# A change to a kernel

A Trainium2 kernel in raw Bass. Each change is traced through the code before it is run; then its result is given, and at the end why.

## The inputs

From the reference program:

~~~python
D_MODEL = 1024
BATCH = 1
SEQ = 256
DEPTH = 2
DEC_BATCH = 8
DEC_SEQ = 8
PAST_LEN = 1024
PAGE_SIZE = 128
H_A = 4
DK_A = 64
DV_A = 128
RET_CHUNK = 128
H_B = 4
DH_B = 64
DIL_PATTERNS = ((128, 1), (512, 4), (2048, 16))
WIN_MAX = 2048
H_C = 4
DQK_C = 32
DV_C = 64
H_X = 4
DH_X = D_MODEL // H_X
N_MEM = 256
D_FF = 2816
N_BUCKETS = 32
MAX_DISTANCE = 128
BLOCK = 128
ROPE_BASE = 10000.0
LN_EPS = 1e-5
RMS_EPS = 1e-6
NEG_INF = -1e30
DEEPNORM_ALPHA = (2 * DEPTH) ** 0.25
DEEPNORM_BETA = (8 * DEPTH) ** -0.25
IN_SPLITS = (H_A * DK_A, H_A * DK_A, H_A * DV_A, H_A * DV_A, H_B * DH_B, H_B * DH_B, H_B * DH_B, H_C * 2 * DQK_C, H_C * 2 * DQK_C, H_C * DV_C)
D_IN = sum(IN_SPLITS)
D_MIX = H_A * DV_A + H_B * DH_B + H_C * DV_C
kernel_name = "hybrid_ret_dilated_diff_step"
~~~

The reference program's inputs, by name, type and shape:

~~~text
x_prompt: float32 [1, 256, 1024]
x_sample: float32 [8, 8, 1024]
mem_prompt: float32 [1, 256, 1024]
cache_diff_k: float32 [80, 2, 128, 4, 64]
cache_diff_v: float32 [80, 2, 128, 4, 64]
cache_win_k: float32 [8, 2, 1024, 4, 64]
cache_win_v: float32 [8, 2, 1024, 4, 64]
state_ret: float32 [8, 2, 4, 64, 128]
cache_mem_k: float32 [8, 2, 256, 4, 256]
cache_mem_v: float32 [8, 2, 256, 4, 256]
page_table: int32 [8, 8]
w_in: float32 [2, 1024, 3072]
w_out: float32 [2, 1024, 1024]
diff_lambda: float32 [2, 4, 32]
diff_subln_g: float32 [2, 64]
rel_bias: float32 [32, 8]
w_xq: float32 [2, 1024, 1024]
w_xk: float32 [2, 1024, 1024]
w_xv: float32 [2, 1024, 1024]
w_xo: float32 [2, 1024, 1024]
ffn1_in: float32 [2, 1024, 5632]
ffn1_out: float32 [2, 2816, 1024]
ffn2_in: float32 [2, 1024, 5632]
ffn2_out: float32 [2, 2816, 1024]
ln_g: float32 [2, 4, 1024]
ln_b: float32 [2, 4, 1024]
~~~

## The kernel

This version passes the check below. Parts that the changes do not touch are left out, as marked.

~~~python
import math
from contextlib import ExitStack
import numpy as np
import concourse.bass as bass
from concourse import mybir
F32 = mybir.dt.float32
F32R = mybir.dt.float32r
I32 = mybir.dt.int32
ALU = mybir.AluOpType
ACT = mybir.ActivationFunctionType
AX = mybir.AxisListType
P = 128
D = 1024
KD = D // P
SEQ, DB, DT = 256, 8, 8
NS = DB * DT
T = SEQ + NS
L = 2
PAST, PAGE = 1024, 128
NPG = PAST // PAGE
F = 2816
NF = F // P
HX = 4
NH = 2 * HX
NBUCKET = 32
WK = 768
OFF = PAST + DT - 1
NU = 1288
ALPHA = (2 * L) ** 0.25
LN_EPS, RMS_EPS = 1e-5, 1e-6
NEG = -1e30
LOW = -3.0e38
XSCALE = 256.0 ** -0.5
RING = 4
SEGMENTS = [("w16", 22), ("w11", 16), ("w16", 32), ("w16", 22), ("w11", 16)]
SLOTS = sum(n for _, n in SEGMENTS)
POS_FFN1, POS_MIX, POS_FFN2 = 0, 38, 70
FFN_SLOTS = NF + 2 * KD
assert SLOTS % RING == 0
MIXER = [(k, i) for k in ("diff_dec", "win_dec", "win_pro", "diff_pro") for i in range(4)]
CROSS = [(k, i) for k in ("cross_dec", "cross_pro") for i in range(4)]
ITEMS = MIXER + CROSS
NI = len(ITEMS)
BATCHES = [3 if k == "diff_dec" else 1 for k, _ in ITEMS]
BEFORE = [sum(BATCHES[:i]) for i in range(NI)]
NB = sum(BATCHES)
DVE_STEPS = 79
CHUNK_DECAY = [float(np.float32(np.exp(DT * np.log1p(-2.0 ** (-5.0 - h))))) for h in range(HX)]
class Signal:
    def __init__(self, sem, per_layer, first=0):
        self.sem, self.per_layer, self.first = sem, per_layer, first
    def upto(self, layer, n):
        return layer * self.per_layer + (self.first + n)
def view(ap, dims):
    ap = ap[:]
    return bass.AP(ap.tensor, ap.offset, [list(ap.ap[0])] + [list(d) for d in dims])
def build(nc, a, o):
    ctx = ExitStack()
    with ctx:
        def sb(name, shape, dt=F32):
            return ctx.enter_context(nc.sbuf_tensor(name, shape, dt))
        def sem(name):
            return ctx.enter_context(nc.semaphore(name))
        def signal(name, per_layer, first=0):
            return Signal(sem(name), per_layer, first)
# ... lines 66 to 68 left out
        xT_at = nc.sbuf_base
        xT = sb("xT", [P, KD, T])
        yT = sb("yT", [P, KD, T])
        tok = sb("tok", [P, 3, 1024])
        hid_at = nc.sbuf_base
# ... lines 74 to 81 left out
        s_pro = sb("s_pro", [64, HX, P])
        bias_pro = sb("bias_pro", [P, NH, 256])
        bias_dd = sb("bias_dd", [P, PAST])
        bias_dn = sb("bias_dn", [P, 4, NS])
        bias_wd = sb("bias_wd", [64, WK])
        bias_wn = sb("bias_wn", [64, 4, NS])
        decay = sb("decay", [P, HX, 256])
        decay_s = sb("decay_s", [NS, HX, NS])
        qdec = sb("qdec", [P, HX, 4, NS])
        kmask = sb("kmask", [NS, HX, DB])
        kdec = sb("kdec", [P, 2, HX])
        cos = sb("cos", [P, 3, 32])
        sin = sb("sin", [P, 3, 32])
        ident = sb("ident", [P, P])
        heads_d = sb("heads_d", [P, 256])
        heads_w = sb("heads_w", [64, 256])
        token_d = sb("token_d", [P, 4, NS])
        token_w = sb("token_w", [64, 4, NS])
        gate = sb("gate", [P, 2, T])
        params = sb("params", [P, L, 130])
        cur = sb("cur", [P, 130])
        subg = sb("subg", [P, L, 64])
# ... lines 104 to 108 left out
        lnst = sb("lnst", [P, 3, 3])
        pt = sb("pt", [1, DB * NPG], I32)
        ps = ctx.enter_context(nc.psum_tensor("ps", [P, 8, 512], F32))
        def part(name, shape, at):
            return nc.alloc_sbuf_tensor_at(name, shape, F32R, offset=at)
        w_high = part("w_high", [P, 2, 2048], cache_at)
        w_low = part("w_low", [P, 2, 2048], cache_at + 2 * 2048 * 4)
        x_high = part("x_high", [P, KD, T], s_dec_at)
        x_low = part("x_low", [P, KD, T], xT_at)
        h_high = part("h_high", [P, NF, T], hid_at)
        h_low = part("h_low", [P, NF, T], fm_at)
        hflat = hid[:, :, :].rearrange("p a b -> p (a b)")
        def tmat(r0, r1, g, c, n):
            return hflat[r0:r1, 2048 * g + c:2048 * g + c + n]
# ... lines 123 to 139 left out
        kx = fm[:, :, :].rearrange("p a b -> p (a b)")[0:NS, 0:2048].rearrange("p (h g d) -> p h g d", h=HX, g=DB)
        sq = fm[:, :, :].rearrange("p a b -> p (a b)")[:, 0:768]
        own_d = [hflat[:, 6144 + 256 * n:6400 + 256 * n] for n in range(3)] + [gate[:, 0, 0:256]]
        own_w = [tflat[0:64, 2304 + 256 * n:2560 + 256 * n] for n in range(3)] + [gate[0:64, 1, 0:256]]
        qxT = fm[:, :, 0:256]
        onehot = hflat[0:NBUCKET, 0:NU]
        counts = hflat[0:NH, 1288:1288 + NU]
        brow = hflat[0:NH, 2576:2576 + NU]
        hank_d = hflat[0:32, 3864:3864 + 1032]
        hank_w = hflat[0:32, 4896:4896 + 1032]
        rel = hflat[0:NBUCKET, 5928:5936]
        selJ = hflat[:, 5936:6064]
        sel_d = hflat[0:32, 6064:6192]
        sel_w = hflat[0:32, 6192:6256]
        mask_d = hflat[:, 6256:6288].rearrange("p (g b) -> p g b", g=4)
        mask_w = hflat[0:64, 6288:6320].rearrange("p (g b) -> p g b", g=4)
        lamv = hflat[:, 6320:6320 + 256].rearrange("p (l v d) -> p l v d", l=L, v=4)
        lamt = hflat[:, 6576:6576 + 128]
        lconst = hflat[:, 6704:6704 + 8]
        hank = tflat[:, 0:2048].rearrange("p (h c) -> p h c", h=NH)
        w_ready = [signal(f"w_ready{i}", 16 * SLOTS // RING) for i in range(RING)]
        w_used = signal("w_used", SLOTS, RING)
        k_ready = [signal(f"k_ready{i}", 16 * (4 * NPG + 8)) for i in range(2)]
        v_ready = [signal(f"v_ready{i}", 16 * (4 * NPG + 8)) for i in range(2)]
        const_in = sem("const_in")
        hank_in = sem("hank_in")
        brow_out = sem("brow_out")
        set_pe, set_act, set_dve = sem("set_pe"), sem("set_act"), sem("set_dve")
        dve_step = signal("dve_step", DVE_STEPS)
        own_set = sem("own_set")
        cur_done = signal("cur_done", 1)
        a_psum = signal("a_psum", 2 * NF)
        silu_done = signal("silu_done", 2 * NF)
        hi_w = signal("hi_w", 2 * FFN_SLOTS)
        lo_w = signal("lo_w", 2 * FFN_SLOTS)
        hi_x = signal("hi_x", 8, 4)
        lo_x = signal("lo_x", 8)
        prod_done = signal("prod_done", 2 * NF)
        hi_h = signal("hi_h", 2 * NF)
        gate_done = signal("gate_done", 2 * NF, 2)
        out_psum = signal("out_psum", 8)
        res_done = signal("res_done", 32)
        tok_psum = signal("tok_psum", 8)
        var_done = signal("var_done", 4)
        sd_done = signal("sd_done", 4)
        par_done = signal("par_done", 4)
        norm_dve = signal("norm_dve", 4)
        norm_act = signal("norm_act", 4)
        xt_psum = signal("xt_psum", 32)
# ... lines 189 to 194 left out
        tm_dve = signal("tm_dve", 9)
# ... lines 196 to 219 left out
        y_done = signal("y_done", 1)
        y_psum = signal("y_psum", 6)
        y_act = signal("y_act", 6)
        mem_in = signal("mem_in", 16)
        mk_psum = signal("mk_psum", 4)
        mk_act = signal("mk_act", 8)
        mv_psum = signal("mv_psum", 2)
        mv_dve = signal("mv_dve", 4)
        qx_psum = signal("qx_psum", 4)
        qx_act = signal("qx_act", 8)
        qc_zero = signal("qc_zero", 1)
        out_prj = signal("out_prj", 32)
        out_st = signal("out_st", 32)
        out_mem = signal("out_mem", 32)
        out_x = sem("out_x")
        def banks(b, r0, r1, n):
            return view(ps[r0:r1, b, 0:1], [[1, n]])
        def layer_of(ap, l):
            return ap[bass.ds(l, 1)].rearrange("a p c -> (a p) c")
        passed = {e: sem(f"passed_{e}") for e in ("sp", "pe", "dve")}
        def wait_apart(eng, name, awaited, value):
            eng.wait_ge(awaited, value)
            eng.sem_inc(passed[name], 1)
        block = ctx.enter_context(nc.Block())
        CONSTS = [(xT[:], "x"), (decay[:], "decay"), (decay_s[:], "decay_s"), (qdec[:], "qdec"),
                  (kmask[:], "kmask"), (kdec[:], "kdec"), (cos[:], "cos"), (sin[:], "sin"), (ident[:], "ident"),
                  (onehot, "onehot"), (counts, "counts"), (rel, "rel_bias"), (selJ, "selJ"), (sel_d, "sel_d"),
                  (sel_w, "sel_w"), (mask_d, "mask_d"), (mask_w, "mask_w"), (lconst, "lconst"),
                  (heads_d[:], "heads_d"), (heads_w[:], "heads_w"), (token_d[:], "token_d"), (token_w[:], "token_w"),
                  (pt[:], "page_table"), (params[:, :, 0:128], "ln")]
        @block.sync
        def _(sp):
            for dst, name in CONSTS:
                sp.dma_start(dst, a[name]).then_inc(const_in, 16)
            for dst, name, n in ((lamv, "diff_lambda", L * 128), (subg, "diff_subln_g", L * 64)):
                sp.dma_start(view(dst, [[1, n]]), bass.AP(a[name].tensor, 0, [[0, P], [1, n]])).then_inc(const_in, 16)
            sp.wait_ge(set_dve, 1)
            sp.dma_start(a["brow"], brow).then_inc(brow_out, 16)
            sp.wait_ge(brow_out, 16)
            for h in range(NH):
                src = bass.AP(a["brow"].tensor, h * NU + OFF - 255, [[1, P], [1, 256]])
                sp.dma_start(hank[:, h, :], src).then_inc(hank_in, 16)
            for h in range(HX):
                for dst, h0 in ((hank_w, 0), (hank_d, HX)):
                    src = bass.AP(a["brow"].tensor, (h0 + h) * NU, [[1, DT], [1, 1032]])
                    sp.dma_start(dst[DT * h:DT * h + DT, :], src).then_inc(hank_in, 16)
            sp.wait_ge(const_in, 16 * (len(CONSTS) + 2))
            with sp.Fori(0, L) as l:
                def page_numbers(g):
                    return [nc.values_load_multi_w_load_instructions(
                        pt[0:1, bass.ds(g * (2 * NPG) + b2 * NPG, NPG)], [mybir.EngineType.SP],
                        min_val=0, max_val=a["dk"].shape[0] - 1,
                        skip_runtime_bounds_check_because="a page table holds numbers of pages of its cache")[1]
                        for b2 in range(2)]
                def pages(numbers, what, ready, slot0):
                    for b2 in range(2):
                        for pg in range(NPG):
                            src = a[what][bass.ds(numbers[b2][pg], 1), bass.ds(l, 1)].rearrange("a b p c -> (a b p) c")
                            sp.dma_start(cache[:, slot0 + b2, 256 * pg:256 * pg + 256], src).then_inc(ready[b2].sem, 16)
                def diff_keys(numbers, before):
                    if before:
                        wait_apart(sp, "sp", s_psum.sem, s_psum.upto(l, before))
                    pages(numbers, "dk", k_ready, 0)
                def diff_values(numbers, before):
                    if before:
                        wait_apart(sp, "sp", o_psum.sem, o_psum.upto(l, before))
                    pages(numbers, "dv", v_ready, 2)
                def pair(name, used, before, g, ready, slot0, n):
                    sp.wait_ge(used.sem, used.upto(l, before) + g)
                    for b2 in range(2):
                        src = a[name][bass.ds(l, 1), bass.ds(g * 2 + b2, 1)].rearrange("a b p c -> (a b p) c")
                        sp.dma_start(cache[:, slot0 + b2, 0:n], src).then_inc(ready[b2].sem, 16)
                def win_keys(g):
                    pair("wk", s_psum, 4, g, k_ready, 0, 2 * WK)
                def win_values(g):
                    pair("wv", o_psum, 4, g, v_ready, 2, 2 * WK)
                def cross_keys(g, before):
                    pair("ck", s_psum, before, g, k_ready, 0, 2048)
                def cross_values(g, before):
                    pair("cv", o_psum, before, g, v_ready, 2, 2048)
                def outputs_of_projections():
                    sp.wait_ge(fm_done.sem, fm_done.upto(l, 8))
                    sp.wait_ge(tm_dve.sem, tm_dve.upto(l, 9))
                    sp.dma_start(o["fm"][bass.ds(l, 1)].rearrange("a p c t -> (a p) c t"),
                                 view(fm[:, 2, 0:1], [[4 * T, 2], [1, 2 * T]])).then_inc(out_prj.sem, 16)
                    sp.dma_start(o["tm"][bass.ds(l, 1)].rearrange("a p g c -> (a p) g c"),
                                 view(tmat(0, P, 0, 1536, 1), [[2048, 3], [1, 512]])).then_inc(out_prj.sem, 16)
                numbers = [page_numbers(0)]
                wait_apart(sp, "sp", w_used.sem, w_used.upto(l, POS_FFN1 + FFN_SLOTS))
# ... lines 309 to 326 left out
                wait_apart(sp, "sp", st_act.sem, st_act.upto(l, 1))
# ... lines 328 to 332 left out
                sp.dma_start(memT, a["memT"]).then_inc(mem_in.sem, 16)
                cross_keys(1, len(MIXER))
                with sp.Fori(2, 4) as g:
                    cross_keys(g, len(MIXER))
                    cross_values(g - 1, len(MIXER))
                cross_values(3, len(MIXER))
                sp.wait_ge(mk_act.sem, mk_act.upto(l, 8))
                sp.dma_start(layer_of(o["mk"], l), view(mkT, [[1, 2048]])).then_inc(out_mem.sem, 16)
# ... lines 341 to 343 left out
            sp.wait_ge(x_dve.sem, x_dve.upto(L - 1, 16))
            sp.dma_start(o["x"], xT[:]).then_inc(out_x, 16)
            sp.wait_ge(out_prj.sem, out_prj.upto(L - 1, 32))
            sp.wait_ge(out_mem.sem, out_mem.upto(L - 1, 32))
# ... lines 348 to 350 left out
        def _(pool):
            with pool.Fori(0, L) as l:
                def load(name, r, at, idx):
                    n = a[name].shape[2]
                    pool.wait_ge(w_used.sem, w_used.upto(l, 1 - RING) + at)
                    pool.dma_start(ring[:, r, 0:n],
                                   a[name][bass.ds(l * (a[name].shape[0] // L) + idx, 1)].rearrange("a p c -> (a p) c")
                                   ).then_inc(w_ready[r].sem, 16)
                pos, index = 0, {"w16": 0, "w11": 0}
                for name, count in SEGMENTS:
                    whole = count // RING * RING
                    with pool.Fori(0, whole // RING) as turn:
                        i = turn * RING
                        for j in range(RING):
                            load(name, (pos + j) % RING, i + (pos + j), i + (index[name] + j))
                    for j in range(whole, count):
                        load(name, (pos + j) % RING, pos + j, index[name] + j)
                    pos += count
                    index[name] += count
        @block.tensor
        def _(pe):
            mm = nc.tensor.matmul
            def tr(out, in_):
                return nc.tensor.transpose(out, in_, ident[0:in_.shape[0], 0:in_.shape[0]])
            pe.sem_inc(w_used.sem, RING)
            pe.wait_ge(const_in, 16 * (len(CONSTS) + 2))
            for i in range(3):
                w = min(512, NU - 512 * i)
                last = mm(ps[0:NH, i, 0:w], rel, onehot[:, 512 * i:512 * i + w], start=True, stop=True)
            last.then_inc(set_pe, 1)
            pe.wait_ge(hank_in, 16 * (NH + 2 * HX))
            for h in range(NH):
                last = mm(ps[:, 3 + h // 2, 256 * (h % 2):256 * (h % 2) + 256], selJ, hank[:, h, :],
                          start=True, stop=True)
            last.then_inc(set_pe, 1)
            mm(ps[:, 0, :], sel_d, hank_d[:, 0:512], start=True, stop=True)
            mm(ps[:, 1, :], sel_d, hank_d[:, 512:1024], start=True, stop=True)
            mm(ps[:, 2, 0:DT], sel_d, hank_d[:, 1024:1032], start=True, stop=True).then_inc(set_pe, 1)
            pe.wait_ge(set_dve, 4)
            mm(ps[0:64, 0, 0:256], sel_w, hank_w[:, 0:512].rearrange("p (a c) -> p a c", c=16)[:, :, 0:8],
               start=True, stop=True)
            mm(ps[0:64, 1, :], sel_w, hank_w[:, 512:1024], start=True, stop=True)
            mm(ps[0:64, 2, 0:DT], sel_w, hank_w[:, 1024:1032], start=True, stop=True).then_inc(set_pe, 1)
            pe.wait_ge(set_dve, 5)
            with pe.Fori(0, L) as l:
                def slot(pos, add=0):
                    r = w_ready[pos % RING]
                    pe.wait_ge(r.sem, r.upto(l, 16 * (pos // RING + 1)) + add)
                    return ring[:, pos % RING, :]
                def x_ready(u):
                    pe.wait_ge(x_dve.sem, x_dve.upto(l, 4 * u))
                    wait_apart(pe, "pe", x_act.sem, x_act.upto(l, 4 * u))
                def split_product(out, r, tile, high, low, first, last):
                    w = slice(tile * P, (tile + 1) * P)
                    mm(out, w_high[:, r, w], high, start=first, stop=False)
                    mm(out, w_high[:, r, w], low, start=False, stop=False)
                    return mm(out, w_low[:, r, w], high, start=False, stop=last)
                def ffn_in(u):
                    wait_apart(pe, "pe", lo_x.sem, lo_x.upto(l, 4 * (u + 1)))
                    def chunk(j, i):
                        pe.wait_ge(lo_w.sem, lo_w.upto(l, FFN_SLOTS * u + j + 1) + i)
                        pe.wait_ge(gate_done.sem, gate_done.upto(l, NF * u + j - 1) + i)
                        for half, done in ((0, a_psum), (1, w_used)):
                            for k in range(KD):
                                last = split_product(ps[:, 2 * (j % 2) + half, 0:T], j % 2, half * KD + k,
                                                     x_high[:, k, :], x_low[:, k, :], k == 0, k == KD - 1)
                            last.then_inc(done.sem, 1)
                    whole = NF // RING * RING
# ... lines 419 to 425 left out
                def back_to_tokens(u, m):
                    pe.wait_ge(res_done.sem, res_done.upto(l, 8 * u + m + 1))
                    for g in range(3):
                        w = min(P, T - P * g)
                        last = tr(ps[0:w, 2 + 2 * g + m // 4, P * (m % 4):P * (m % 4) + P], yT[:, m, P * g:P * g + w])
                    if m % 4 == 3:
                        last.then_inc(tok_psum.sem, 1)
                def project_ffn(u, f):
# ... lines 434 to 445 left out
                    back_to_tokens(u, KD - 1)
                def chunks(pos0, src, n, free, even):
                    for m in range(KD):
                        if m % 2 == 0:
                            w = slot(pos0 + m // 2)
                        free(m)
                        for k in range(KD):
                            last = mm(ps[:, m % 2, 0:n], w[:, ((m % 2) * KD + k) * P:((m % 2) * KD + k + 1) * P],
                                      src[:, k, :], start=(k == 0), stop=(k == KD - 1))
                        last.then_inc((w_used if m % 2 else even).sem, 1)
                        yield m
                def project(u, pos0):
                    def free(m):
                        if m >= 2:
                            pe.wait_ge(res_done.sem, res_done.upto(l, 8 * u + m - 1))
                    for m in chunks(pos0, xT, T, free, out_psum):
                        if m:
                            back_to_tokens(u, m - 1)
                    back_to_tokens(u, KD - 1)
                def back_to_features(u):
                    pe.wait_ge(norm_dve.sem, norm_dve.upto(l, u + 1))
                    pe.wait_ge(norm_act.sem, norm_act.upto(l, u + 1))
                    for m in range(KD):
                        if m >= 2:
                            x = x_dve if m % 2 else x_act
                            pe.wait_ge(x.sem, x.upto(l, 4 * u + m // 2))
                        for g in range(3):
                            w = min(P, T - P * g)
                            last = tr(ps[:, m % 2, P * g:P * g + w], tok[0:w, g, P * m:P * m + P])
                        last.then_inc(xt_psum.sem, 1)
                def projections():
                    def free(m):
                        if m >= 2:
                            pe.wait_ge(fm_done.sem, fm_done.upto(l, m - 1))
                    for _ in chunks(POS_MIX, xT, T, free, fm_psum):
                        pass
                    for n in range(4):
                        for g in range(3):
# ... lines 484 to 491 left out
                            for k in range(KD):
                                if g == 0 and k % 4 == 0:
                                    slot(POS_MIX + 4 + 2 * n + k // 4)
                                last = mm(ps[0:w, 2 + i % 2, :], xT[:, k, P * g:P * g + w],
                                          ring[:, (POS_MIX + 4 + 2 * n + k // 4) % RING, 512 * (k % 4):512 * (k % 4) + 512],
                                          start=(k == 0), stop=(k == KD - 1))
# ... lines 498 to 503 left out
                    def free(m):
                        if m >= 2:
                            pe.wait_ge(mk_act.sem, mk_act.upto(l, m - 1))
# ... lines 507 to 525 left out
                def cache_in(ready, s, b2):
                    r = ready[b2]
                    pe.wait_ge(r.sem, r.upto(l, 16 * (NPG * min(s + 1, 4) + max(s - 3, 0))))
# ... lines 529 to 647 left out
                def attention(first, end):
                    scores(first, first)
                    for i in range(first, end):
                        if i + 1 < end:
                            scores(i + 1, first)
                        transposes(i, first)
                        values(i, first)
                def retention():
                    pe.wait_ge(o_done.sem, o_done.upto(l, len(MIXER)))
                    for b, at in ((0, 0), (1, 256)):
                        for c in range(2):
# ... lines 659 to 661 left out
                    for h in range(HX):
                        for r in (0, 64):
                            last = mm(ps[r:r + 64, 2, 64 * h:64 * h + 64], tmat(0, NS, 2, 64 * h, 64), ident[0:NS, 0:NS],
                                      start=True, stop=True)
                    last.then_inc(rt_psum.sem, 1)
                    for h in range(HX):
                        last = mm(ps[0:64, 3, 64 * h:64 * h + 64], tmat(0, NS, 2, 256 + 64 * h, 64), ident[0:NS, 0:NS],
                                  start=True, stop=True)
                    last.then_inc(rt_psum.sem, 1)
                    pe.wait_ge(rt_act.sem, rt_act.upto(l, 2))
                    def head_scores(h):
                        r = 64 * (h % 2)
                        q, k = qTp[r:r + 64, h // 2, :], kTp[r:r + 64, h // 2, :]
                        if h >= 2:
                            pe.wait_ge(ra_done.sem, ra_done.upto(l, h - 1))
                        mm(ps[:, 4 + h % 2, 0:256], k[:, 0:128], q, start=True, stop=True)
                        mm(ps[:, 4 + h % 2, 256:384], k[:, 128:256], q[:, 128:256], start=True, stop=True)\
                            .then_inc(ra_psum.sem, 1)
# ... lines 680 to 740 left out
                pe.wait_ge(q_built.sem, q_built.upto(l, 1))
                attention(0, len(MIXER))
                retention()
                project(1, POS_MIX + 12)
                memory()
                back_to_features(1)
                x_ready(2)
                def free(m):
                    if m >= 2:
                        pe.wait_ge(qx_act.sem, qx_act.upto(l, m - 1))
                for _ in chunks(POS_MIX + 24, xT, T, free, qx_psum):
                    pass
                pe.wait_ge(qx_act.sem, qx_act.upto(l, 8))
                attention(len(MIXER), NI)
                pe.wait_ge(o_done.sem, o_done.upto(l, NI))
                project(2, POS_MIX + 28)
                back_to_features(2)
                ffn_in(1)
                project_ffn(3, 1)
                back_to_features(3)
        @block.scalar
        def _(act):
            fn = nc.scalar.activation
            act.sem_inc(x_act.sem, 1)
            act.wait_ge(set_dve, 2)
            fn(small[:, 4:8], small[:, 0:4], ACT.Exp).then_inc(set_act, 1)
            act.wait_ge(const_in, 16 * (len(CONSTS) + 2))
            fn(x_high[:], xT[:], ACT.Copy).then_inc(hi_x.sem, 4)
            with act.Fori(0, L) as l:
                def high_weights(f, s, add=0):
                    pos = (POS_FFN1, POS_FFN2)[f] + s
                    n = 2048 if s < NF else 11 * P
                    r = w_ready[pos % RING]
                    act.wait_ge(r.sem, r.upto(l, 16 * (pos // RING + 1)) + 4 * add)
                    if s >= 2:
                        act.wait_ge(w_used.sem, w_used.upto(l, pos - 1) + add)
                    fn(w_high[:, pos % 2, 0:n], ring[:, pos % RING, 0:n], ACT.Copy).then_inc(hi_w.sem, 1)
                high_weights(0, 0)
                high_weights(0, 1)
                act.wait_ge(cur_done.sem, cur_done.upto(l, 1))
                def ffn_gate(u):
                    def chunk(j, i):
                        act.wait_ge(a_psum.sem, a_psum.upto(l, NF * u + j + 1) + i)
                        fn(gate[:, j % 2, :], ps[:, 2 * (j % 2), 0:T], ACT.Silu).then_inc(silu_done.sem, 1)
                        high_weights(u, j + 2, i)
                    whole = NF // RING * RING
                    with act.Fori(0, whole // RING) as turn:
                        i = turn * RING
                        for j in range(RING):
                            chunk(j, i)
                    for j in range(whole, NF):
                        chunk(j, 0)
                    for s in range(NF + 2, FFN_SLOTS):
                        high_weights(u, s)
                def high_x(u, pair):
                    act.wait_ge(x_act.sem, x_act.upto(l, 4 * u + pair + 1))
                    act.wait_ge(x_dve.sem, x_dve.upto(l, 4 * u + pair + 1))
                    c = slice(2 * pair, 2 * pair + 2)
                    fn(x_high[:, c, :], xT[:, c, :], ACT.Copy).then_inc(hi_x.sem, 1)
                def norm(u, fill=None):
                    act.wait_ge(var_done.sem, var_done.upto(l, u + 1))
                    fn(lnst[:, :, 1], lnst[:, :, 0], ACT.Sqrt).then_inc(sd_done.sem, 1)
                    act.wait_ge(par_done.sem, par_done.upto(l, u + 1))
                    fn(tok[:, 1, :], banks(4, 0, P, 1024), ACT.Identity, bias=lnst[:, 1, 2:3],
                       scale=lnst[:, 1, 1:2]).then_inc(norm_act.sem, 1)
                    if fill:
# ... lines 807 to 809 left out
                    for m in range(0, KD, 2):
                        act.wait_ge(xt_psum.sem, xt_psum.upto(l, 8 * u + m + 1))
                        fn(xT[:, m, :], ps[:, 0, 0:T], ACT.Identity, bias=cur[:, 64 + 8 * u + m:65 + 8 * u + m], scale=cur[:, 8 * u + m:8 * u + m + 1]
                           ).then_inc(x_act.sem, 1)
                        if u >= 2 and m:
# ... lines 815 to 817 left out
                def mk_copies():
                    for m in range(KD):
                        if m % 2:
                            act.wait_ge(w_used.sem, w_used.upto(l, POS_MIX + 16 + m // 2 + 1))
                        else:
                            act.wait_ge(mk_psum.sem, mk_psum.upto(l, m // 2 + 1))
                        fn(mkT[:, m, :], ps[:, m % 2, 0:256], ACT.Copy).then_inc(mk_act.sem, 1)
                def exponentials(i):
                    kind, n = ITEMS[i]
# ... lines 827 to 832 left out
                    for j, (r0, r1, at, w) in enumerate(parts):
                        cross = kind[:5] == "cross"
                        src = banks(b0, r0, r1, 512)[:, at:at + w] if cross else p[r0:r1, at:at + w]
                        last = fn(p[r0:r1, at:at + w], src, ACT.Exp, bias=st[r0:r1, 4 + j:5 + j],
                                  scale=XSCALE if cross else 1.0, accum_out=st[r0:r1, 8 + j:9 + j])
                    last.then_inc(e_done.sem, 1)
                def copies(i):
                    kind, n = ITEMS[i]
                    t = pT[i % 2]
                    for b in range(BATCHES[i]):
                        act.wait_ge(t_psum.sem, t_psum.upto(l, BEFORE[i] + b + 1))
                        if kind == "diff_dec":
                            last = (fn(t[:, 512 * b:512 * b + 512], ps[:, 6, :], ACT.Copy) if b < 2 else
                                    fn(t[0:NS, 1024:1152], ps[0:NS, 6, 0:P], ACT.Copy))
                        elif kind == "win_dec":
                            fn(t[:, 0:384], ps[:, 6, 0:384], ACT.Copy)
                            last = fn(t[0:NS, 384:448], ps[0:NS, 6, 384:448], ACT.Copy)
                        else:
                            w = {"cross_dec": 128, "cross_pro": 512}.get(kind, 384)
                            last = fn(t[:, 0:w], ps[:, 6, 0:w], ACT.Copy)
                        last.then_inc(t_done.sem, 1)
                def attention(first, end):
                    exponentials(first)
                    for i in range(first, end):
                        copies(i)
                        if i + 1 < end:
                            exponentials(i + 1)
                ffn_gate(0)
                norm(0)
                for m in range(8):
# ... lines 863 to 866 left out
                    scale = {0: 64 ** -0.5, 2: 32 ** -0.5}.get(m // 2, 1.0)
                    fn(fm[:, m, :], ps[:, m % 2, 0:T], ACT.Copy, scale=scale).then_inc(fm_done.sem, 1)
                for g in range(3):
                    if g < 2:
# ... lines 871 to 873 left out
                    w = min(P, T - P * g)
                    fn(tmat(0, w, g, 1024, 512), ps[0:w, 2 + (6 + g) % 2, :], ACT.Silu).then_inc(tm_act.sem, 1)
                attention(0, len(MIXER))
                for b, dst, scale in ((0, qTp, 1.0), (1, kTp, 0.125)):
                    act.wait_ge(rt_psum.sem, rt_psum.upto(l, b + 1))
                    fn(view(dst, [[1, 512]]), ps[:, b, :], ACT.Copy, scale=scale).then_inc(rt_act.sem, 1)
                for g, bank in ((0, 6), (1, 7), (2, 3)):
                    act.wait_ge(ro_psum.sem, ro_psum.upto(l, 1 if g < 2 else 2))
                    w = min(P, T - P * g)
                    for h in range(HX):
                        last = fn(ytok[0:w, g, P * h:P * h + P], ps[0:w, bank, P * h:P * h + P], ACT.Square,
                                  accum_out=small[0:w, 12 + 4 * g + h:13 + 4 * g + h])
                last.then_inc(rsq_done.sem, 1)
                act.wait_ge(st_psum.sem, st_psum.upto(l, 1))
                fn(view(s_pro, [[1, 512]]), ps[0:64, 0, :], ACT.Copy).then_inc(st_act.sem, 1)
                act.wait_ge(rss_done.sem, rss_done.upto(l, 1))
                fn(small[:, 24:48], small[:, 0:24], ACT.Sqrt).then_inc(rsd_done.sem, 1)
                for i, c in enumerate((0, 1, 2, 3, 6, 7)):
                    act.wait_ge(y_psum.sem, y_psum.upto(l, i + 1))
                    fn(xT[:, c, :], ps[:, i % 2, 0:T], ACT.Copy).then_inc(y_act.sem, 1)
                norm(1, mk_copies)
                act.wait_ge(qc_zero.sem, qc_zero.upto(l, 1))
                for m in range(KD):
                    if m % 2:
                        act.wait_ge(w_used.sem, w_used.upto(l, POS_MIX + 24 + m // 2 + 1))
                    else:
                        act.wait_ge(qx_psum.sem, qx_psum.upto(l, m // 2 + 1))
                    fn(qxT[:, m, :], ps[:, m % 2, 0:SEQ], ACT.Copy)
                    fn(qc[:, m, :, DT * (m // 2):DT * (m // 2) + DT],
                       ps[:, m % 2, SEQ:T].rearrange("p (b t) -> p b t", b=DB), ACT.Copy).then_inc(qx_act.sem, 1)
                attention(len(MIXER), NI)
                high_weights(1, 0)
                high_weights(1, 1)
                norm(2)
                ffn_gate(1)
                norm(3)
        @block.vector
        def _(dve):
            V = nc.vector
            dve.sem_inc(x_dve.sem, 1)
            dve.sem_inc(gate_done.sem, 2)
            own = [0]
            def own_step(ins):
                own[0] += 1
                ins.then_inc(own_set, 1)
                dve.wait_ge(own_set, own[0])
            V.memset(qd[:], 0.0)
            V.memset(qw[:], 0.0)
            V.memset(small[:], 1.0)
            V.memset(lnst[:], 1.0)
            V.memset(tok[:, 2, :], 0.0)
            V.memset(mean_var[:], 1.0)
            dve.wait_ge(const_in, 16 * (len(CONSTS) + 2))
            V.tensor_scalar(yT[:], xT[:], ALPHA, None, ALU.mult)
            dve.wait_ge(set_pe, 1)
            V.tensor_tensor(brow, banks(0, 0, NH, NU), counts, ALU.add).then_inc(set_dve, 1)
            lv = lamv[:, :, :, :]
            own_step(V.tensor_tensor(lamt.rearrange("p (l v d) -> p l v d", l=L, v=2), lv[:, :, 0::2, :], lv[:, :, 1::2, :],
                                     ALU.mult))
            V.tensor_reduce(small[:, 0:4], lamt.rearrange("p (a d) -> p a d", d=32), AX.X, ALU.add).then_inc(set_dve, 1)
            dve.wait_ge(set_pe, 2)
            V.tensor_copy(view(bias_pro[:, 0, 0:1], [[1, 2048]]), banks(3, 0, P, 2048)).then_inc(set_dve, 1)
            dve.wait_ge(set_pe, 3)
            V.tensor_copy(bias_dd[:], banks(0, 0, P, PAST))
            V.tensor_tensor(view(bias_dn[:, 0, 0:1], [[DT, 32], [1, DT]]), view(ps[:, 2, 0:1], [[0, 32], [1, DT]]),
                            view(mask_d[:, 0, 0:1], [[1, 32], [0, DT]]), ALU.add).then_inc(set_dve, 1)
            dve.wait_ge(set_pe, 4)
            V.tensor_copy(bias_wd[:, 0:256], ps[0:64, 0, 0:256])
            V.tensor_copy(bias_wd[:, 256:768], ps[0:64, 1, :])
            V.tensor_tensor(view(bias_wn[:, 0, 0:1], [[DT, 32], [1, DT]]), view(ps[0:64, 2, 0:1], [[0, 32], [1, DT]]),
                            view(mask_w[:, 0, 0:1], [[1, 32], [0, DT]]), ALU.add).then_inc(set_dve, 1)
            dve.wait_ge(set_act, 1)
            for i in range(L):
                own_step(V.tensor_tensor(params[:, i, 128:129], small[:, 5 + 2 * i:6 + 2 * i], small[:, 4 + 2 * i:5 + 2 * i],
                                         ALU.subtract))
                own_step(V.tensor_tensor(params[:, i, 128:129], params[:, i, 128:129], lconst[:, i:i + 1], ALU.subtract))
                V.scalar_tensor_tensor(params[:, i, 129:130], lconst[:, 5:6], params[:, i, 128:129], lconst[:, 4:5],
                                       ALU.mult, ALU.add)
                own_step(V.tensor_scalar(subg[:, i, :], subg[:, i, :], lconst[:, 2 + i:3 + i], None, ALU.mult))
            with dve.Fori(0, L) as l:
                step = [0]
                def link(ins, alone=False):
                    step[0] += 1
                    ins.then_inc(dve_step.sem, 1)
                    if alone:
                        wait_apart(dve, "dve", dve_step.sem, dve_step.upto(l, step[0]))
                    else:
                        dve.wait_ge(dve_step.sem, dve_step.upto(l, step[0]))
                V.tensor_copy(cur[:], params[:, bass.ds(l, 1), :].rearrange("p a c -> p (a c)"))
                V.tensor_copy(curg[:], subg[:, bass.ds(l, 1), :].rearrange("p a c -> p (a c)")).then_inc(cur_done.sem, 1)
                wait_apart(dve, "dve", cur_done.sem, cur_done.upto(l, 1))
                neglam, sign = cur[:, 128:129], cur[:, 129:130]
                def low_weights(f, s, add=0):
                    pos = (POS_FFN1, POS_FFN2)[f] + s
                    n = 2048 if s < NF else 11 * P
                    dve.wait_ge(hi_w.sem, hi_w.upto(l, FFN_SLOTS * f + s + 1) + add)
                    V.tensor_tensor(w_low[:, pos % 2, 0:n], ring[:, pos % RING, 0:n],
                                    w_high[:, pos % 2, 0:n].bitcast(F32), ALU.subtract).then_inc(lo_w.sem, 1)
                def low_x(f, pair):
                    dve.wait_ge(hi_x.sem, hi_x.upto(l, 4 * (f - 1) + pair + 1))
                    c = slice(2 * pair, 2 * pair + 2)
                    V.tensor_tensor(x_low[:, c, :], xT[:, c, :], x_high[:, c, :].bitcast(F32), ALU.subtract)\
                        .then_inc(lo_x.sem, 1)
                def ffn_gate(u, pos0):
                    def chunk(j, i):
                        dve.wait_ge(silu_done.sem, silu_done.upto(l, NF * u + j + 1) + i)
                        dve.wait_ge(w_used.sem, w_used.upto(l, pos0 + j + 1) + i)
                        h, c = gate[:, j % 2:j % 2 + 1, :], bass.ds(i + j, 1)
                        V.tensor_tensor(h, h, ps[:, 2 * (j % 2) + 1:2 * (j % 2) + 2, 0:T], ALU.mult).then_inc(prod_done.sem, 1)
                        dve.wait_ge(prod_done.sem, prod_done.upto(l, NF * u + j + 1) + i)
                        V.tensor_copy(h_high[:, c, :], h).then_inc(hi_h.sem, 1)
                        dve.wait_ge(hi_h.sem, hi_h.upto(l, NF * u + j + 1) + i)
                        V.tensor_tensor(h_low[:, c, :], h, h_high[:, c, :].bitcast(F32), ALU.subtract)\
                            .then_inc(gate_done.sem, 1)
                        low_weights(u, j + 2, i)
# ... lines 989 to 995 left out
                def statistics(half):
                    for g in range(3):
                        w = min(P, T - P * g)
                        last = V.bn_stats(bn[0:w, g, half, :], ps[0:w, 2 + 2 * g + half, :])
                    return last
                def norm(u, scale, ready, fill=None, after=None):
                    for m in range(KD):
                        ready(m)
                        V.scalar_tensor_tensor(yT[:, m, :], ps[:, m % 2, 0:T], scale, yT[:, m, :], ALU.mult, ALU.add)\
                            .then_inc(res_done.sem, 1)
                        if after:
# ... lines 1007 to 1028 left out
                    for m in range(1, KD, 2):
                        dve.wait_ge(xt_psum.sem, xt_psum.upto(l, 8 * u + m + 1))
                        V.tensor_scalar(xT[:, m, :], ps[:, 1, 0:T], cur[:, 8 * u + m:8 * u + m + 1],
                                        cur[:, 64 + 8 * u + m:65 + 8 * u + m], ALU.mult, ALU.add).then_inc(x_dve.sem, 1)
                        if m > 1:
                            residual(u, m // 2 - 1)
                    residual(u, 3)
                def residual(u, pair):
                    dve.wait_ge(x_dve.sem, x_dve.upto(l, 4 * u + pair + 1))
                    dve.wait_ge(x_act.sem, x_act.upto(l, 4 * u + pair + 1))
                    c = slice(2 * pair, 2 * pair + 2)
                    V.tensor_scalar(yT[:, c, :], xT[:, c, :], ALPHA, None, ALU.mult)
                    if u == 2:
                        low_x(1, pair)
                def ffn_out(f):
                    def ready(m):
                        if m < KD - 1:
                            low_weights(f, NF + 2 * m + 2)
                        dve.wait_ge(w_used.sem, w_used.upto(l, (POS_FFN1, POS_FFN2)[f] + NF + 2 * m + 2))
                    def after(m):
                        if m < KD - 1:
                            low_weights(f, NF + 2 * m + 3)
                    return ready, after
                def square_out(u, pos0):
                    def ready(m):
                        if m % 2:
                            dve.wait_ge(w_used.sem, w_used.upto(l, pos0 + m // 2 + 1))
                        else:
                            dve.wait_ge(out_psum.sem, out_psum.upto(l, 4 * (u - 1) + m // 2 + 1))
                    return ready
                def token_major(n):
                    for g in range(3):
                        if g < 2:
                            dve.wait_ge(tm_psum.sem, tm_psum.upto(l, 2 * n + g + 1))
                        else:
                            dve.wait_ge(w_used.sem, w_used.upto(l, POS_MIX + 4 + 2 * n + 2))
                        w = min(P, T - P * g)
                        V.tensor_copy(tmat(0, w, g, 512 * n, 512), ps[0:w, 2 + (3 * n + g) % 2, :]).then_inc(tm_dve.sem, 1)
                def rotate():
                    dve.wait_ge(tm_dve.sem, tm_dve.upto(l, 3))
                    def bc(t, g):
                        return view(t[:, g, 0:1], [[0, 8], [1, 32]])
                    def half(g, i):
                        return view(tmat(0, P, g, 32 * i, 1), [[64, 8], [1, 32]])
                    for g in range(3):
                        for i, (x, t) in enumerate(((0, cos), (1, sin), (0, sin), (1, cos))):
                            last = V.tensor_tensor(rp[i][:, g, :, :], half(g, x), bc(t, g), ALU.mult)
                    link(last)
# ... lines 1077 to 1094 left out
                def maxima(i):
# ... lines 1096 to 1099 left out
                    else:
                        dve.wait_ge(s_psum.sem, s_psum.upto(l, i + 1))
                    def add_max(r1, at, w, src, bias, j):
                        return V.tensor_tensor_reduce(out=p[0:r1, at:at + w], in0=src, in1=bias, scale=1.0, scalar=LOW,
                                                      op0=ALU.add, op1=ALU.max, accum_out=st[0:r1, j:j + 1])
# ... lines 1105 to 1164 left out
                def attention(first, end):
                    maxima(first)
                    normalise(first)
                    for i in range(first, end):
                        if i + 1 < end:
                            maxima(i + 1)
                        outputs(i)
                        if i + 1 < end:
                            normalise(i + 1)
                def retention():
# ... lines 1175 to 1178 left out
                    V.tensor_tensor(kx[:, :, :, :], view(tmat(0, NS, 2, 256, 1), [[64, HX], [0, DB], [1, 64]]),
                                    view(kmask[:, 0, 0:1], [[DB, HX], [1, DB], [0, 64]]), ALU.mult).then_inc(k_decayed.sem, 1)
                    dve.wait_ge(rt_psum.sem, rt_psum.upto(l, 3))
                    V.tensor_copy(view(qTs, [[1, 256]]), ps[0:64, 2, 0:256])
# ... lines 1183 to 1223 left out
                def mv_copies():
                    for n in range(2):
                        for g in range(2):
                            if g == 0:
                                dve.wait_ge(mv_psum.sem, mv_psum.upto(l, n + 1))
                            else:
                                dve.wait_ge(w_used.sem, w_used.upto(l, POS_MIX + 20 + 2 * n + 2))
                            V.tensor_copy(mvt[:, g, 512 * n:512 * n + 512], ps[:, g, :]).then_inc(mv_dve.sem, 1)
# ... lines 1232 to 1260 left out
    sel_d, sel_w = np.zeros((32, P), f), np.zeros((32, 64), f)
# ... lines 1262 to 1293 left out
    rel = i[None] - j[:, None]
    c["decay"] = np.where(rel[:, None] >= 0, np.exp(lg[None, :, None] * np.maximum(rel, 0)[:, None]), 0).astype(f)
    s = np.arange(NS)
    rel = s[None] - s[:, None]
# ... lines 1298 to 1321 left out
def kernel(**inputs):
# ... lines 1323 to 1326 left out
    def rows_of_features(t):
        return t.T.reshape(KD, P, -1).transpose(1, 0, 2)
# ... lines 1329 to 1333 left out
    ln = [x[k].reshape(L, 4, KD, P).transpose(3, 0, 1, 2).reshape(P, L, 32) for k in ("ln_g", "ln_b")]
    a["ln"] = np.concatenate([ln[0], np.zeros_like(ln[0]), ln[1], np.zeros_like(ln[1])], 2)
    def stationary(w, cols):
        w = w[:, cols]
        n = w.shape[1] // P
        return w.reshape(KD, P, n, P).transpose(1, 2, 0, 3).reshape(P, n // 2, 2048).transpose(1, 0, 2)
    def moving(w, cols):
        w = w[:, cols]
        n = w.shape[1] // 512
        return w.reshape(2, 4, P, n, 512).transpose(3, 0, 2, 1, 4).reshape(2 * n, P, 2048)
    def gate_value(w):
        return w.reshape(KD, P, 2, NF, P).transpose(3, 1, 2, 0, 4).reshape(NF, P, 2048)
    def down(w):
        return w.reshape(2, 11, P, KD, P).transpose(3, 0, 2, 1, 4).reshape(16, P, 1408)
# ... lines 1348 to 1368 left out
    ins = {k: nc.dram_tensor(f"in_{k}", v.shape, mybir.dt.from_np(v.dtype), kind="ExternalInput").ap()
           for k, v in a.items()}
    ins["brow"] = nc.dram_tensor("bias_rows", [NH, NU], F32, kind="Internal").ap()
    shapes = {"x": [P, KD, T], "fm": [L, P, 2, 2 * T], "tm": [L, P, 3, 512], "s_pro": [L, 64, 512],
              "s_dec": [L, P, 2048], "mk": [L, P, 2048], "mv": [L, P, 2048]}
    outs = {k: nc.dram_tensor(f"out_{k}", s, F32, kind="ExternalOutput").ap() for k, s in shapes.items()}
# ... lines 1375 to 1381 left out
    def prompt(t):
        return t[None, :, :SEQ].reshape(1, L, SEQ, HX, 64)
    def decode(t):
        return t[:, SEQ:].reshape(L, DB, DT, HX, 64).transpose(1, 0, 2, 3, 4)
# ... lines 1386 to 1393 left out
~~~

## The check

Each version is built for the chip and then run in the instruction-level simulator with its race detector on. The run must end, and the outputs must be finite and agree with the reference within bounds. A version can fail by a data race, a semaphore race, a deadlock, NaN or inf, wrong values, a read of memory that it has not written, or a refusal by the build. The simulator fills memory that was never written with NaN and refuses most reads of bytes that still belong to an earlier tile. The race detector takes semaphore waits and drains, with what follows from them, as order. Queue order serves between TensorE's matmuls and transposes, except in the row-tile case below; on another engine it does not order a compute instruction's write after an earlier compute instruction's read, whatever the distance. It also counts as data races, when nothing orders them, two engines on one PSUM bank and 32-partition quadrant, reads included; two matmuls from different row tiles of one tiling mode into one bank and quadrant; and two Pool instructions in which different Q7 cores both read or both write the same 16 partitions, the cores being counted from each operand's start partition. A wait on an engine's compute instruction covers its earlier compute instructions. Most reads of SBUF or PSUM bytes last written under another tensor's name are refused, padding included.

## Change 1, to the kernel above

~~~diff
--- before.py
+++ after.py
@@ -161,6 +161,9 @@
         w_used = signal("w_used", SLOTS, RING)
         k_ready = [signal(f"k_ready{i}", 16 * (4 * NPG + 8)) for i in range(2)]
         v_ready = [signal(f"v_ready{i}", 16 * (4 * NPG + 8)) for i in range(2)]
+        bias_in = sem("bias_in")
+        x_in = sem("x_in")
+        small_in = sem("small_in")
         const_in = sem("const_in")
         hank_in = sem("hank_in")
         brow_out = sem("brow_out")
@@ -241,29 +244,32 @@
             eng.wait_ge(awaited, value)
             eng.sem_inc(passed[name], 1)
         block = ctx.enter_context(nc.Block())
-        CONSTS = [(xT[:], "x"), (decay[:], "decay"), (decay_s[:], "decay_s"), (qdec[:], "qdec"),
-                  (kmask[:], "kmask"), (kdec[:], "kdec"), (cos[:], "cos"), (sin[:], "sin"), (ident[:], "ident"),
-                  (onehot, "onehot"), (counts, "counts"), (rel, "rel_bias"), (selJ, "selJ"), (sel_d, "sel_d"),
-                  (sel_w, "sel_w"), (mask_d, "mask_d"), (mask_w, "mask_w"), (lconst, "lconst"),
+        BIAS = [(rel, "rel_bias"), (onehot, "onehot"), (counts, "counts")]
+        SMALL = [(selJ, "selJ"), (sel_d, "sel_d"), (sel_w, "sel_w"), (mask_d, "mask_d"), (mask_w, "mask_w"),
+                 (lconst, "lconst"), (ident[:], "ident"), (params[:, :, 0:128], "ln")]
+        CONSTS = [(decay[:], "decay"), (decay_s[:], "decay_s"), (qdec[:], "qdec"),
+                  (kmask[:], "kmask"), (kdec[:], "kdec"), (cos[:], "cos"), (sin[:], "sin"),
                   (heads_d[:], "heads_d"), (heads_w[:], "heads_w"), (token_d[:], "token_d"), (token_w[:], "token_w"),
-                  (pt[:], "page_table"), (params[:, :, 0:128], "ln")]
+                  (pt[:], "page_table")]
         @block.sync
         def _(sp):
-            for dst, name in CONSTS:
-                sp.dma_start(dst, a[name]).then_inc(const_in, 16)
+            for dst, name in BIAS:
+                sp.dma_start(dst, a[name]).then_inc(bias_in, 16)
+            sp.dma_start(xT[:], a["x"]).then_inc(x_in, 16)
             for dst, name, n in ((lamv, "diff_lambda", L * 128), (subg, "diff_subln_g", L * 64)):
-                sp.dma_start(view(dst, [[1, n]]), bass.AP(a[name].tensor, 0, [[0, P], [1, n]])).then_inc(const_in, 16)
+                sp.dma_start(view(dst, [[1, n]]), bass.AP(a[name].tensor, 0, [[0, P], [1, n]])).then_inc(small_in, 16)
+            for dst, name in SMALL:
+                sp.dma_start(dst, a[name]).then_inc(small_in, 16)
             sp.wait_ge(set_dve, 1)
             sp.dma_start(a["brow"], brow).then_inc(brow_out, 16)
             sp.wait_ge(brow_out, 16)
-            for h in range(NH):
-                src = bass.AP(a["brow"].tensor, h * NU + OFF - 255, [[1, P], [1, 256]])
-                sp.dma_start(hank[:, h, :], src).then_inc(hank_in, 16)
-            for h in range(HX):
-                for dst, h0 in ((hank_w, 0), (hank_d, HX)):
-                    src = bass.AP(a["brow"].tensor, (h0 + h) * NU, [[1, DT], [1, 1032]])
-                    sp.dma_start(dst[DT * h:DT * h + DT, :], src).then_inc(hank_in, 16)
-            sp.wait_ge(const_in, 16 * (len(CONSTS) + 2))
+            sp.dma_start(hank[:, :, :], bass.AP(a["brow"].tensor, OFF - 255, [[1, P], [NU, NH], [1, 256]])).then_inc(hank_in, 16)
+            for dst, h0 in ((hank_d, HX), (hank_w, 0)):
+                src = bass.AP(a["brow"].tensor, h0 * NU, [[NU, HX], [1, DT], [1, 1032]])
+                sp.dma_start(dst, src).then_inc(hank_in, 16)
+            for dst, name in CONSTS:
+                sp.dma_start(dst, a[name]).then_inc(const_in, 16)
+            sp.wait_ge(const_in, 16 * len(CONSTS))
             with sp.Fori(0, L) as l:
                 def page_numbers(g):
                     return [nc.values_load_multi_w_load_instructions(
@@ -373,12 +379,13 @@
             def tr(out, in_):
                 return nc.tensor.transpose(out, in_, ident[0:in_.shape[0], 0:in_.shape[0]])
             pe.sem_inc(w_used.sem, RING)
-            pe.wait_ge(const_in, 16 * (len(CONSTS) + 2))
+            pe.wait_ge(bias_in, 16 * len(BIAS))
             for i in range(3):
                 w = min(512, NU - 512 * i)
                 last = mm(ps[0:NH, i, 0:w], rel, onehot[:, 512 * i:512 * i + w], start=True, stop=True)
             last.then_inc(set_pe, 1)
-            pe.wait_ge(hank_in, 16 * (NH + 2 * HX))
+            pe.wait_ge(small_in, 16 * (len(SMALL) + 2))
+            pe.wait_ge(hank_in, 16 * 3)
             for h in range(NH):
                 last = mm(ps[:, 3 + h // 2, 256 * (h % 2):256 * (h % 2) + 256], selJ, hank[:, h, :],
                           start=True, stop=True)
@@ -762,10 +769,10 @@
         def _(act):
             fn = nc.scalar.activation
             act.sem_inc(x_act.sem, 1)
+            act.wait_ge(x_in, 16)
+            fn(x_high[:], xT[:], ACT.Copy).then_inc(hi_x.sem, 4)
             act.wait_ge(set_dve, 2)
             fn(small[:, 4:8], small[:, 0:4], ACT.Exp).then_inc(set_act, 1)
-            act.wait_ge(const_in, 16 * (len(CONSTS) + 2))
-            fn(x_high[:], xT[:], ACT.Copy).then_inc(hi_x.sem, 4)
             with act.Fori(0, L) as l:
                 def high_weights(f, s, add=0):
                     pos = (POS_FFN1, POS_FFN2)[f] + s
@@ -923,10 +930,12 @@
             V.memset(lnst[:], 1.0)
             V.memset(tok[:, 2, :], 0.0)
             V.memset(mean_var[:], 1.0)
-            dve.wait_ge(const_in, 16 * (len(CONSTS) + 2))
-            V.tensor_scalar(yT[:], xT[:], ALPHA, None, ALU.mult)
+            dve.wait_ge(bias_in, 16 * len(BIAS))
             dve.wait_ge(set_pe, 1)
             V.tensor_tensor(brow, banks(0, 0, NH, NU), counts, ALU.add).then_inc(set_dve, 1)
+            dve.wait_ge(x_in, 16)
+            V.tensor_scalar(yT[:], xT[:], ALPHA, None, ALU.mult)
+            dve.wait_ge(small_in, 16 * (len(SMALL) + 2))
             lv = lamv[:, :, :, :]
             own_step(V.tensor_tensor(lamt.rearrange("p (l v d) -> p l v d", l=L, v=2), lv[:, :, 0::2, :], lv[:, :, 1::2, :],
                                      ALU.mult))
@@ -950,6 +959,7 @@
                 V.scalar_tensor_tensor(params[:, i, 129:130], lconst[:, 5:6], params[:, i, 128:129], lconst[:, 4:5],
                                        ALU.mult, ALU.add)
                 own_step(V.tensor_scalar(subg[:, i, :], subg[:, i, :], lconst[:, 2 + i:3 + i], None, ALU.mult))
+            dve.wait_ge(const_in, 16 * len(CONSTS))
             with dve.Fori(0, L) as l:
                 step = [0]
                 def link(ins, alone=False):
~~~

### Trace

1. The hunks in order.
   - Hunk 1 adds semaphores `bias_in`, `x_in`, `small_in`.
   - Hunk 2 splits the constants into `BIAS` (3), `x`, two broadcasts plus `SMALL` (8), and `CONSTS` (12, now issued after the hank loads). It also merges 16 hank DMAs into 3.
   - Hunk 3 changes PE: `bias_in` first, then `small_in`, then `hank_in` 48. The `const_in` wait is gone.
   - Hunk 4 changes ACT: the `x_high` copy moves before Exp, behind `x_in` only. The `const_in` wait is gone.
   - Hunk 5 changes DVE: the brow add comes first, then the `yT` scale, then the `small_in` wait.
   - Hunk 6 adds DVE's `const_in` wait just before its loop.

2. Counts. `BIAS` sends 3 x 16 = 48, awaited as `16 * len(BIAS)` = 48. `x_in` gets one DMA, awaited at 16. `small_in` gets 2 + 8 = 10 DMAs, 160, awaited as `16 * (len(SMALL) + 2)` = 160. `const_in` gets 12 DMAs (decay, decay_s, qdec, kmask, kdec, cos, sin, four heads/token tensors, page_table), 192, awaited as 192. `hank_in` gets 3 DMAs, 48, awaited as 48. Each wait asks for the full total. As the Trainium skill's DMA page says, only the full count means that the data landed; none of these waits is partial, so increments of different DMAs cannot stand in for one another.

3. Is every old constant still loaded? The old list had 24 entries. The new ones are 3 + 1 + 8 + 12 = 24, with the same names. None is lost.

4. The merged hank load. Old: head h starts at `h * NU + OFF - 255`, pattern `[[1, P], [1, 256]]`. New: offset 1031 - 255 = 776 with `[[1, P], [NU, NH], [1, 256]]`, into `hank[:, :, :]` of shape [128, 8, 256]. Partition p, head h, column c gives 776 + p + 1288h + c, the same. The last element within a row is 776 + 127 + 255 = 1158, under 1288. Shapes agree on both sides.

5. The merged `hank_d` and `hank_w` loads. The source is `[[NU, HX], [1, DT], [1, 1032]]` from `h0 * NU`, that is 4 x 8 x 1032. The destination is 32 partitions x 1032. In element order, row 8h + t receives (h0 + h) * 1288 + t + c, which is what the old `dst[DT * h:DT * h + DT, :]` received. For h = 0, t = 0 it is row 0; for h = 2, t = 3 it is row 19; for h = 3, t = 7 it is row 31, last column 7 + 1031 = 1038, in bounds. `hank_d` uses h0 = 4, as before. The SBUF side steps partitions only in dim 0, so the rule against partition steps in later dims is kept; the split is on the DRAM side.

6. Can the builder refuse that pair, [4, 8, 1032] against [32, 1032]? Element counts are both 33024. The DMA page has the engine count as a divisor of both slowest dims, here 4 and 32, so k = 4, and mentions copies whose two sides' dims are split differently. The Trainium skill does not say whether the builder wants equal shapes, and the printed passing DMAs all have equal ones. No printed line refuses it; some risk stays open.

7. The brow chain. DVE now runs `wait_ge(bias_in, 48)`, `wait_ge(set_pe, 1)`, then the add of `banks(0, 0, NH, NU)` and `counts`. PE wrote banks 0 to 2 from `rel` and `onehot` after `bias_in`. SP waits `set_dve` 1, stores, waits `brow_out` 16, then reads DRAM. PE rewrites banks 0 to 2 only after `hank_in`, which follows DVE's read. No two engines meet in a bank.

8. PE's later setup operands. `selJ`, `sel_d` and `sel_w` are in `SMALL`; `hank` and its relatives are under `hank_in`. `ident` is also in `SMALL`, before any transpose. All are awaited before the second matmul group.

9. Is DVE's use of late constants covered? `mask_d`, `mask_w`, `lconst`, `lamv`, `subg` and `params` belong to `small_in`, awaited before `lamt`. decay, cos, heads and token tensors are awaited before `dve.Fori`. `neglam` and `sign` sources sit in params columns 128 and 129, outside the DMA's columns 0 to 127.

10. PE and ACT no longer await `const_in`. In the loop PE first does `wait_apart(pe, "pe", lo_x.sem, ...)`. `low_x` is defined inside DVE's loop, so its increments follow DVE's `const_in` wait. ACT has only the ring copies before `act.wait_ge(cur_done.sem, ...)`, and `cur_done` also comes from inside that loop. Thus even an unprinted read of a constant on those engines is ordered transitively. SP keeps its own full wait before reading `pt`.

11. ACT's early `x_high`. It formerly followed `set_dve` 2, hence DVE's memsets, so the new freedom needs aliasing to be tested. `x_high` starts at `s_dec_at` and takes 8 x 320 x 4 = 10240 bytes. The state output has 2048 floats, and `s_pro` adds 512: together 2560 floats, the same size. Setup writes on DVE include `qd`, `qw`, `small`, `lnst`, `tok[:, 2, :]`, `mean_var` and `yT`. Placement of `qd` and `qw` is not printed, but their zeros are set once, before both layers, while `x_high` is rewritten every layer; a shared placement would already break layer 1 unless an unseen line clears them again. No conflict can be shown from the printed lines.

12. `xT` itself. ACT and DVE both only read it in setup. `x_low` lies over `xT`. Can its first write overtake the `yT` scale's read? `own_step` on `lamt` follows and waits on `own_set` 1, which covers the earlier DVE instruction. ACT's read is covered by `hi_x`: the first `low_x` waits for pair + 1, from 1 to 4, and the copy adds 4 at once.

13. `small`: the memset, then `tensor_reduce` into columns 0 to 3. The `own_step` wait still stands between them. ACT's Exp still waits `set_dve` 2, and DVE reads its result after `set_act` 1.

14. Does a setup DMA meet a later reuse of `hid`? All constants inside `hflat` are in `BIAS` or `SMALL`, and DVE waits for both before writing `h_high`. PE's reads of them end with `set_pe` 4, also awaited. The late `CONSTS` land in dedicated tensors. `hank` fills columns 0 to 2047; the passing views over `tflat` run to column 3072, the size of `tok`, whose memset touches columns 2048 upward, so they stay apart.

15. Could there be a cycle? SP needs `set_dve` 1, which needs `bias_in` and `set_pe` 1, both available from SP's first DMAs. The late `const_in` loads need only `brow_out`. DVE's final wait therefore ends.

16. Weighing: counts, order and values close. The riskiest new access is the 32-partition hank load from a 4 x 8 source; step 5 fixes its values, while its acceptance is unproven. Next is the early `x_high` write, closed by `act.wait_ge(x_in, 16)` for its input. The forecast is a pass.

Verdict before the run: it passes the check (chance of passing: 83 in 100).

### Result

The version passed the check.

## Why change 1 passed

A near version failed with a data race:

~~~text
RaceCondition: Single-core race (core 0)
READ(cos) without proper synchronization with prior op WRITE(cos) that updates const_in to 96, but this READ only waited on const_in >= 0. The prior op is SDMA packets on HWDGE queue of SP (qSPDynamicHW) engines 0,1,2,3,4,5,6,7,8,9,10,11,12,13,14,15 (#23 on engine 0).
Prior Instruction I-83 :  SP DMACopy out=[dt.float32@cos_set:[[96, 128], [1, 96]]] in=[dt.float32@in_cos_set:[[96, 128], [1, 96]]] queue=qSPDynamicHW mode=Copy oob_is_err=True cce_op=AluOpType.bypass single_packet=False ant_dge_precooked=True  update:S[const_in]+=16
[cut]
~~~

From that version to this one:

~~~diff
--- before.py
+++ after.py
@@ -960,4 +960,5 @@
                                        ALU.mult, ALU.add)
                 own_step(V.tensor_scalar(subg[:, i, :], subg[:, i, :], lconst[:, 2 + i:3 + i], None, ALU.mult))
+            dve.wait_ge(const_in, 16 * len(CONSTS))
             with dve.Fori(0, L) as l:
                 step = [0]
~~~

The riskiest point is the constants that now load last. SP issues `CONSTS` after the `hank_in` loads, and the change takes the `const_in` wait away from PE, ACT and DVE's setup. Only `dve.wait_ge(const_in, 16 * len(CONSTS))`, just before `dve.Fori`, orders DVE's loop after them: 12 DMAs, 192, the full total.

In the loop, `rotate` reads `cos` and `sin`. Its other printed waits, such as `tm_dve`, say nothing about SP's loads. The near version lacks just this wait, and its message says so: the read of `cos` "only waited on const_in >= 0", while the write brings the count to 96. `cos` is the sixth entry of `CONSTS`, and 6 x 16 = 96. The reader is likely the multiply in `rotate`; the message does not name it.

PE and ACT need no wait of their own for these loads. `lo_x` and `cur_done` are incremented inside DVE's loop, after the wait. The deciding rule, in the check and the message, is that a read must be ordered after its writer by semaphore waits and drains, with what follows from them; here that is DVE's wait reaching the increments of the loads. The DMA page adds that only the full count shows landed data.

The other semaphore totals also match: 48, 16, 160 and 48. The merged loads address the same elements as before.

On a chip. No chip run of this version is shown, and a pass in the simulator leaves that open.

The trace in hindsight. The forecast was right. Steps 9 and 10 decided it: DVE's wait covers its own loop and, through `lo_x` and `cur_done`, PE and ACT.

Step 14 is false in "All constants inside `hflat` are in `BIAS` or `SMALL`": `lamv` is in neither list. It is one of two broadcast DMAs, counted in the 160 of `small_in`, so the conclusion stands.

Step 16 puts the hank load and the early `x_high` write first, and passes over the wait whose removal fails.

The pass settles step 6's doubt: the build accepts the [4, 8, 1032] source against 32 partitions. Step 11 rested on unprinted placements of `qd` and `qw` and on the unprinted shape of `s_dec`; the run shows no conflict.

To carry over. When constant loads are split over several semaphores and moved later, list for each constant its first reader on every engine, and find the wait, direct or through another engine's signal, that reaches the full total of that constant's semaphore.
